# A change to a kernel

A Trainium2 kernel in Tile. Each change is traced through the code before it is run; then its result is given, and at the end why.

## The inputs

From the reference program:

~~~python
D_MODEL = 1024
BATCH = 1
SEQ = 2048
DEPTH = 1
DEC_BATCH = 1
DEC_SEQ = 512
PAST_LEN = 128
N_META = 16
GRID_W = 64
NA_HEADS = 8
NA_HEAD_DIM = 64
NA_WIDTH = NA_HEADS * NA_HEAD_DIM
NA_WIN_ROWS = 8
NA_WIN_COLS = 16
WA_Q_HEADS = 8
WA_KV_HEADS = 2
WA_HEAD_DIM = 64
WA_WIDTH = WA_Q_HEADS * WA_HEAD_DIM
WA_KV_WIDTH = WA_KV_HEADS * WA_HEAD_DIM
WINDOW = 128
BLOCK = 128
T5_BUCKETS = 32
T5_MAX_DIST = 128
RMS_EPS = 1e-6
NEG_INF = -1e30
IN_SIZES = (NA_WIDTH, NA_WIDTH, NA_WIDTH, NA_WIDTH,
            WA_WIDTH, WA_KV_WIDTH, WA_KV_WIDTH, WA_WIDTH,
            D_MODEL, D_MODEL)
IN_WIDTH = sum(IN_SIZES)
kernel_name = 'hybrid_na_window_gqa_encoder'
_drawn_inputs = setup_inputs
def setup_inputs(seed: int = 0) -> dict:
    key = jax.random.key(seed)
    ks = jax.random.split(key, 12)
    nrm = jax.random.normal
    return {
        'x_prompt': nrm(ks[0], (BATCH, SEQ, D_MODEL), jnp.float32),
        'x_sample': nrm(ks[1], (DEC_BATCH, DEC_SEQ, D_MODEL), jnp.float32),
        'meta_tokens': nrm(ks[2], (N_META, D_MODEL), jnp.float32),
        'norm_g': 1.0 + 0.05 * nrm(ks[3], (DEPTH, D_MODEL), jnp.float32),
        'w_in': nrm(ks[4], (DEPTH, D_MODEL, IN_WIDTH), jnp.float32) * D_MODEL ** -0.5,
        'na_rpb': 0.5 * nrm(ks[5], (DEPTH, NA_HEADS, 2 * NA_WIN_ROWS - 1, 2 * NA_WIN_COLS - 1), jnp.float32),
        'sink_logit': nrm(ks[6], (DEPTH, WA_Q_HEADS), jnp.float32),
        'w_proj_a': nrm(ks[7], (DEPTH, NA_WIDTH, D_MODEL), jnp.float32) * NA_WIDTH ** -0.5,
        'w_proj_b': nrm(ks[8], (DEPTH, WA_WIDTH, D_MODEL), jnp.float32) * WA_WIDTH ** -0.5,
        'w_out': nrm(ks[9], (DEPTH, D_MODEL, D_MODEL), jnp.float32) * D_MODEL ** -0.5,
        't5_bias': 0.5 * nrm(ks[10], (T5_BUCKETS, WA_Q_HEADS), jnp.float32),
        'final_g': 1.0 + 0.05 * nrm(ks[11], (D_MODEL,), jnp.float32),
    }
def setup_inputs(seed=0):
    import zlib
    import numpy as np
    out = dict(_drawn_inputs(seed))
    spreads = {}
    factors = {'meta_tokens': 3.479, 'norm_g': 8.0, 'na_rpb': 2.69, 'sink_logit': 8.0, 't5_bias': 3.852}
    for name, (base, spread) in spreads.items():
        noise = np.random.default_rng([zlib.crc32(name.encode()), seed]).standard_normal(out[name].shape)
        drawn = base * np.exp(spread * noise) if base else spread * noise
        out[name] = __import__('jax').numpy.asarray(drawn.astype(out[name].dtype))
    for name, factor in factors.items():
        out[name] = (out[name] * factor).astype(out[name].dtype)
    return out
~~~

## The kernel

This version passes the check below. Parts that the changes do not touch are left out, as marked.

~~~python
from contextlib import ExitStack, nullcontext
from itertools import chain, islice
import concourse.bass as bass
import concourse.tile as tile
from concourse import mybir
from concourse.masks import make_identity
from concourse._compat import with_exitstack
F32 = mybir.dt.float32
F32R = mybir.dt.float32r
I32 = mybir.dt.int32
AF = mybir.ActivationFunctionType
ALU = mybir.AluOpType
PSUM = bass.MemoryType.PSUM
DRAM = bass.MemoryType.DRAM
P = 128
D_MODEL = 1024
KT = D_MODEL // P
N_META = 16
GRID_W = 64
# ... lines 20 to 22 left out
WTOK = 512
# ... lines 24 to 26 left out
CG = ((0, 24), (8, 32), (24, 32), (40, 24))
META_COLS = (8, 24, 40)
# ... lines 29 to 66 left out
def encoder_block(ctx: ExitStack, tc: tile.TileContext, xT, x_end, w_in, w_pa, w_pb, w_o, norm_g, final_g,
# ... lines 68 to 70 left out
    dram = ctx.enter_context(tc.tile_pool(name="dram", bufs=1, space=DRAM))
# ... lines 72 to 74 left out
    qb_d = {(w, p): dt(f"qb{w}{p}", [P, 2, WTOK]) for w in range(NWIN) for p in range(4)}
    ka_d = [dt(f"ka{p}", [P, 2, TOK]) for p in range(4)]
    kam_d = [dt(f"kam{p}", [P, 2, GRID_W]) for p in range(4)]
    kb_d = dt("kb", [P, 2, 2, TOK])
    kbm_d = dt("kbm", [P, 2, 2, EXTRA])
    va_d = [dt(f"va{p}", [2, TOK // GRID_W * 8, 8, P]) for p in range(4)]
    va0_d = [dt(f"va0{p}", [2, P, 6, P]) for p in range(4)]
    vrow_d = [dt(f"vrow{p}", [8, 8, 2, P]) for p in range(4)]
    vb_d = dt("vb", [TOK, 2, P])
    vbm_d = dt("vbm", [N_META, 2, P])
    z_d = {(b, w, p): dt(f"z{b}{w}{p}", [P, WTOK]) for b in "ab" for w in range(NWIN) for p in range(4)}
    pre_d = dt("pre", [P, 4, 7, WTOK])
    wo_d = [dt(f"wo{c}", [P, 2, KT, WTOK]) for c in range(2)]
    g_d = {(b, w, f): dt(f"g{b}{w}{f}", [P, WTOK]) for b in "ab" for w in range(NWIN) for f in range(KT)}
# ... lines 89 to 95 stand in the diff
    ng = const.tile([P, KT], F32, name="ng")
    nc.scalar.dma_start(ng, norm_g)
    fg = const.tile([P, KT], F32, name="fg")
    nc.scalar.dma_start(fg, final_g)
    def f32(ap):
        return ap.bitcast(F32)
    last_move = [None]
    def move(out, in_):
        last_move[0] = nc.sync.dma_start(*(f32(a) if a.dtype == F32R else a for a in (out, in_)))
        return last_move[0]
    def mm3(ps, wh, wl, uh, ul, first, last):
        nc.tensor.matmul(ps, wh, uh, start=first, stop=False)
        nc.tensor.matmul(ps, wh, ul, start=False, stop=False)
        nc.tensor.matmul(ps, wl, uh, start=False, stop=last)
    def rsqrt(small, sq, m, nc_):
        ve, hv, r, t = (small.tile([P, 8], F32, tag=f"rs{i}", name=f"rs{i}")[:m, :nc_] for i in range(4))
        nc.vector.tensor_scalar(ve, sq, 1.0 / D_MODEL, EPS, ALU.mult, ALU.add)
        nc.vector.tensor_scalar(r.bitcast(I32), ve.bitcast(I32), 1, None, ALU.arith_shift_right)
        nc.vector.tensor_scalar(r.bitcast(I32), r.bitcast(I32), -1.0, float(0x5F3759DF), ALU.mult, ALU.add)
        nc.vector.tensor_scalar(hv, ve, -0.5, None, ALU.mult)
        for _ in range(3):
            if nc_ == 1:
                nc.vector.scalar_tensor_tensor(t, r, hv, r, ALU.mult, ALU.mult)
            else:
                nc.vector.tensor_mul(t, r, hv)
# ... lines 121 to 132 stand in the diff
                             ident[:m, None, :m].broadcast_to([m, nc_, m]),
                             r[:m, :, None].broadcast_to([m, nc_, m]))
    def spread(psum, tag, dg, m, nc_):
# ... lines 136 to 141 stand in the diff
    def fetch_w(src):
        raw = wpool.tile([P, KT * P], F32, tag="wraw", name="wraw")
        if len(src.shape) == 3:
            move(raw.rearrange("p (a f) -> p a f", a=2), src.rearrange("a p f -> p a f"))
        else:
            move(raw, src)
        return raw
    def split_part(h, l, r, eng=None):
        nc.scalar.copy(h, r)
        low[0] = (eng or lo_eng[0]).tensor_sub(l, r, f32(h)).ins
    def split_w(raw, engines=()):
        wt = wpool.tile([P, 2, KT * P], F32R, tag="wt", name="wt")
        for i, c in enumerate(range(0, KT * P, 4 * P)):
            split_part(wt[:, 0, c : c + 4 * P], wt[:, 1, c : c + 4 * P], raw[:, c : c + 4 * P], *engines[i : i + 1])
        return wt
    class Weights:
        def __init__(self, srcs):
# ... lines 159 to 161 left out
            self.split(0)
# ... lines 163 to 165 left out
        def split(self, i):
            if i < len(self.srcs):
                self.wt[i] = split_w(self.raw.pop(i))
        def next(self):
# ... lines 170 to 172 left out
            self.split(i + 1)
            return self.wt.pop(i)
    last = ExitStack()
    uxp = last.enter_context(tc.tile_pool(name="uxp", bufs=1, side="right"))
    ev = last.enter_context(tc.tile_pool(name="ev", bufs=4, side="right"))
    UW = WTOK + N_META
    PITCH = WTOK + GRID_W
    def split(out_h, out_l, src, scale=None):
        if scale is None:
            nc.scalar.copy(out_h, src)
            nc.vector.tensor_sub(out_l, src, f32(out_h))
        else:
            nc.scalar.mul(out_h, src, scale)
            nc.vector.scalar_tensor_tensor(out_l, src, scale, f32(out_h), ALU.mult, ALU.subtract)
    def project(wt, u, c0, n, pool, tag):
        ps = pool.tile([P, WTOK], F32, tag=tag, name="mm")
        for k in range(KT):
            s = slice(k * P, (k + 1) * P)
            mm3(ps[:, :n], wt[:, 0, s], wt[:, 1, s], u[0][:, k, c0 : c0 + n], u[1][:, k, c0 : c0 + n],
                k == 0, k == KT - 1)
# ... lines 193 to 200 left out
    def combine(dst, ps, other):
        if other is None:
            nc.scalar.copy(dst, ps)
        else:
            mark[0] = other[0](dst, ps, other[1]).ins
    def put_act(dst, func, ps, other):
        t = ev.tile([P, 2, WTOK], F32, tag="ev", name="eva")[:, 0, :]
# ... lines 208 to 211 left out
        if func == AF.Tanh:
            nc.scalar.activation(t, src, func, scale=0.5)
            nc.vector.tensor_scalar(t, t, 0.5, 0.5, ALU.mult, ALU.add)
# ... lines 215 to 220 left out
        for ps in project(wt, u, 0, WTOK, pool, tag):
# ... lines 222 to 225 left out
    up = sb.enter_context(tc.tile_pool(name="up", bufs=1))
    st = sb.enter_context(tc.tile_pool(name="st", bufs=2))
    ph.enter_context(tc.manual_schedule(engines={mybir.EngineType.PE, mybir.EngineType.SP}))
    ps_mm = ph.enter_context(tc.tile_pool(name="ps_mm", bufs=5, space=PSUM))
    ps_t = ph.enter_context(tc.tile_pool(name="ps_t", bufs=3, space=PSUM))
    def operand(i, shape, name):
        return (up if i < 5 else uxp).tile(shape, F32R, tag=f"u{i}", name=name)
    def prep_last(meta):
        w = NWIN - 1
        uh, ul = (operand(i, [P, KT, PITCH], f"u4{i}") for i in (5, 6))
        us[w] = (uh, ul, us[w][2] if w in us else uxp.tile([P, UW + N_META], F32, tag="rs4", name="rs4")[:, :UW])
        rs = us[w][2]
        for k in range(0, KT, 2):
            rows = xT[k * P : (k + 2) * P]
            xt = ev.tile([P, 2, WTOK], F32, tag="ev", name="xt")
            move(xt, rows[:, w * WTOK : (w + 1) * WTOK].rearrange("(k p) t -> p k t", p=P))
            if meta and k == 0:
                xm = st.tile([P, KT, N_META], F32, tag="xm", name="xm", bufs=1)
                move(xm, xT[:, TOK:].rearrange("(k p) t -> p k t", p=P))
            for j in range(2):
# ... lines 246 to 248 left out
                nc.vector.scalar_tensor_tensor(ul[:, k + j, :WTOK], xt[:, j, :], g, f32(h), ALU.mult, ALU.subtract)
            if meta:
                nc.scalar.activation(xt, xt, AF.Square)
                if k == 0:
                    nc.vector.tensor_add(rs[:, :WTOK], xt[:, 0, :], xt[:, 1, :])
                else:
                    for j in range(2):
                        nc.vector.tensor_add(rs[:, :WTOK], rs[:, :WTOK], xt[:, j, :])
        if not meta:
            return
        t = ev.tile([P, WTOK], F32, tag="t", name="xms", bufs=3)
        a, b = (t[:, i * P : (i + 1) * P].rearrange("p (k m) -> p k m", m=N_META) for i in range(2))
        nc.vector.tensor_mul(a, xm, ng[:, :, None].broadcast_to([P, KT, N_META]))
        mh, ml = uh[:, :, WTOK:UW], ul[:, :, WTOK:UW]
        nc.scalar.copy(mh, a)
        nc.vector.tensor_sub(ml, a, f32(mh))
        nc.scalar.activation(b, xm, AF.Square)
        for n in (4, 2):
            nc.vector.tensor_add(b[:, :n], b[:, :n], b[:, n : 2 * n])
        nc.vector.tensor_add(rs[:, WTOK:], b[:, 0], b[:, 1])
        yield
        sq = st.tile([P, 32], F32, tag="sq", name="sq", bufs=1)[:, :5]
        nc.vector.memset(sq, 1.0)
        v = ps_t.tile([P, WTOK], F32, tag="vt", name="fin_v")
        for c in range(4):
            nc.tensor.matmul(v[:, c : c + 1], rs[:, c * P : (c + 1) * P], ones[:, 0:1], start=True, stop=True)
        nc.tensor.matmul(v[:N_META, 4:5], rs[:, WTOK:], ones[:, 0:1], start=True, stop=True)
        nc.scalar.copy(sq[:, :4], v[:, :4])
        nc.scalar.copy(sq[:N_META, 4:5], v[:N_META, 4:5])
        r = rsqrt(uxp, sq, P, 5)
        dgs = [ev.tile([P, WTOK], F32, tag="t", name="rs_dg", bufs=3) for _ in range(2)]
        diagonal(dgs[0], r[:, :4], P)
        diagonal(dgs[1], r[:N_META, 4:5], N_META)
        yield
        for dg, c0, m, nc_ in (dgs[0], 0, P, 4), (dgs[1], WTOK, N_META, 1):
            nc.scalar.copy(rs[:, c0 : c0 + nc_ * m], spread(ps_t, "vt", dg, m, nc_)[:, : nc_ * m])
        yield
    b11, b12, b21, b22 = range(4)
    def scale(x, kk, j, rss):
        g = ng[:, kk + 4 * (j // 2) : kk + 4 * (j // 2) + 1]
        nc.vector.scalar_tensor_tensor(x, x, g, rss[j % 2], ALU.mult, ALU.mult)
    def part(ops, i, kk, src):
        h = ops[i][:, 0, kk, :]
        nc.scalar.copy(h, src)
# ... lines 293 to 303 left out
    def prep_first(sp, wa, loaded):
        sub = nc.vector.tensor_sub
        tts = sp.tile([P, 2, WTOK], F32, tag="tt", name="tt")
        rss = [sp.tile([P, WTOK], F32, tag=f"rs{i}", name=f"rsp{i}") for i in range(2)]
        xs = [st.tile([P, 4, WTOK], F32, tag="x0", name="x0", bufs=1)]
# ... lines 309 to 318 left out
        for i, eng in ((1, nc.gpsimd), (0, nc.vector)):
            for j in (i, 2 + i):
                for kk in (0, 2):
                    sq = ev.tile([P, 2, WTOK], F32, tag="ev", name="sq")
                    nc.scalar.activation(sq, xs[j][:, kk : kk + 2], AF.Square)
                    if j == i and kk == 0:
                        eng.tensor_add(rss[i], sq[:, 0, :], sq[:, 1, :])
                    else:
                        for y in range(2):
                            eng.tensor_add(rss[i], rss[i], sq[:, y, :])
        yield
        v = ps_t.tile([P, WTOK], F32, tag="vt", name="fin_v")
        for i in range(2):
            for c in range(4):
                nc.tensor.matmul(v[:, 4 * i + c : 4 * i + c + 1], rss[i][:, c * P : (c + 1) * P], ones[:, 0:1],
                                 start=True, stop=True)
        r = rsqrt(uxp, v[:, :8], P, 8)
        dgs = [ev.tile([P, WTOK], F32, tag="t", name="rs_dg", bufs=3) for _ in range(2)]
        for i in range(2):
            diagonal(dgs[i], r[:, 4 * i : 4 * i + 4], P)
        yield
        for i in range(2):
            nc.scalar.copy(rss[i], spread(ps_t, "vt", dgs[i], P, 4))
        yield
        ops = operands(wa)
        for kk in range(4):
            x = [t[:, kk] for t in xs]
            t1, t3, t2, t4 = x[b12], tts[:, 0, :], tts[:, 1, :], x[b21]
            with after_mark():
                scale(x[b12], kk, b12, rss)
                scale(x[b22], kk, b22, rss)
                sub(t3, x[b22], x[b12])
            yield
            with after_mark():
                scale(x[b11], kk, b11, rss)
# ... lines 354 to 356 left out
            yield
            with after_mark():
                sub(t2, x[b22], t1)
                part(ops, 3, kk, t1)
                scale(x[b21], kk, b21, rss)
            yield
            with after_mark():
                part(ops, 2, kk, t2)
                part(ops, 1, kk, x[b21])
                sub(t4, x[b21], t2)
            yield
# ... lines 368 to 397 stand in the diff
                move(x0[:, 2 * half : 2 * half + 2],
# ... lines 399 to 409 stand in the diff
                scale(x[j], kk, j, rss)
            nc.vector.tensor_sub(tt[:, 0], x[b22], x[b12])
            nc.vector.tensor_sub(x[b12], x[b12], x[b11])
            nc.vector.tensor_sub(tt[:, 1], x[b22], x[b12])
            t4 = ev.tile([P, 2, WTOK], F32, tag="ev", name="t4")[:, 0]
            nc.vector.tensor_sub(t4, x[b21], tt[:, 1])
            yield
            move(pre_d[:, kk, 0:4], x0)
            move(pre_d[:, kk, 4:6], tt)
            move(pre_d[:, kk, 6], t4)
            yield
    def prep_end():
        t = st.tile([P, 4, WTOK], F32R, tag="x0", name="wos", bufs=1)
        for c in range(2):
            for k in range(KT):
# ... lines 425 to 432 left out
    def prep_second(sp, wa):
        ts = []
        def load(kk):
# ... lines 436 to 438 left out
            ts.append(t)
# ... lines 440 to 442 left out
        x3 = st.tile([P, 4, WTOK], F32, tag="x0", name="x0", bufs=1)
        yield
        ops = operands(wa)
        for kk in range(4):
            for i, j in (4, 3), (0, 0), (3, 1), (2, 4), (1, 2):
                with after_mark():
                    part(ops, i, kk, ts[kk][:, j])
# ... lines 450 to 460 left out
    def later(steps, fn, *args):
        queue.append([steps, fn, args])
    def tick():
# ... lines 464 to 467 left out
        for _, fn, args in due:
            fn(*args)
    def put_q(br, w, p, ps, other):
        src = ps
        if other is not None:
            src = ev.tile([P, WTOK], F32, tag="t", name="tq", bufs=3)
            combine(src, ps, other)
        e = ev.tile([P, 2, WTOK], F32R, tag="ev", name="evq")
# ... lines 476 to 480 left out
        split(hi, lo, src)
# ... lines 482 to 485 left out
    def put_k(br, w, p, src):
        e = ev.tile([P, 2, WTOK], F32R, tag="ev", name="evk")
        split(e[:, 0, :], e[:, 1, :], src, 0.125)
        ws = slice(w * WTOK, (w + 1) * WTOK)
# ... lines 490 to 494 left out
    km = st.tile([P, 2, GRID_W], F32R, tag="km", name="km", bufs=1)
    def put_k_meta(br, p, src):
        c0, n = (META_COLS[0], len(META_COLS)) if br == "a" else (0, 1)
        if p == 0:
            nc.vector.memset(f32(km), 0.0)
        hi, lo = (km[:, i, c0 : c0 + n * N_META].rearrange("p (n m) -> p n m", m=N_META) for i in range(2))
        split(hi, lo, src[:, None, :].broadcast_to([P, n, N_META]), 0.125)
# ... lines 502 to 506 left out
    def transposed(dst, src, nch, n):
        tp = ps_t.tile([P, WTOK], F32, tag="vt", name="vt")
        for c in range(nch):
            nc.tensor.transpose(tp[:n, c * P : (c + 1) * P], src[:, c * P : c * P + n], ident)
        tv = tp[:n, : nch * P].rearrange("p (c g f) -> p c g f", g=2, f=64)
        dv = dst[:n, :, :nch].rearrange("p g c (h f) -> p c g h f", h=2)
        split(dv[:, :, :, 0, :], dv[:, :, :, 1, :], tv)
    def put_v_blocks(br, w, p, t):
        e = ev.tile([P, 2, WTOK], F32R, tag="ev", name="evv").rearrange("p i t -> p (i t)")
        ev4 = e.rearrange("p (b i f) -> p b i f", i=2, f=32)
        h, l = ev4[:, :, 0], ev4[:, :, 1]
        for x in range(2) if br == "a" else ():
            c = slice(x * 256, (x + 1) * 256)
# ... lines 520 to 522 left out
        nc.scalar.copy(h, f32(l))
# ... lines 524 to 526 left out
    def store_v_blocks(br, w, p, e, q):
        rows, g, f0 = slice(32 * q, 32 * q + 32), q // 2, q % 2 * 32
        for x in range(2):
# ... lines 530 to 533 left out
            else:
                c0 = 64 * x + f0
# ... lines 536 to 539 left out
        vn = ev.tile([P, 2, 4, P], F32R, tag="ev", name="vn")
# ... lines 541 to 617 left out
    def alone(f, wt, held):
        w = NWIN - 1
        u = us[w]
        rs = u[2]
# ... lines 622 to 632 left out
        for c0, n in (0, 256), (256, 272):
# ... lines 634 to 675 left out
        yield dict(x1=x1, p6=x2[:, :, lo], p5=x2[:, :, hi], p7=x3,
                   p4=x4[:, :, lo], p3=x4[:, :, hi])
    def sides_first(raws, x1):
        ss = [t[:, i] for t in (ev.tile([P, 2, WTOK], F32, tag="ev", name="s") for _ in range(2)) for i in range(2)]
        steps = sides(raws, x1, ss, nc.vector, None)
# ... lines 681 to 686 left out
        for kk in range(4):
# ... lines 688 to 692 left out
    def bank(name):
        return ps_mm.tile([P, WTOK], F32, tag="mm", name=name)
# ... lines 695 to 707 left out
    def pairs(pp, wa, wb, fs, a, x, raw1, ahead, at, opening):
        u = us[wa]
        add = nc.vector.tensor_add
        tail = None
        def close(f1, f2, x, a, e, u2):
# ... lines 713 to 715 left out
            store(f1, wb, e, (add, u2))
        def step(j, place):
            if (j, place) in at:
                next(ahead)
        lag[0] = 2
        raws = [fetch_pair(pp, fs[1], raw1)]
        for j, (f1, f2) in enumerate(fs):
            end = j + 1 == len(fs)
            step(j, 0)
            pool = ev if end else pp[1]
# ... lines 726 to 729 left out
            if j + 2 < len(fs):
                raws.append(fetch_pair(pp, fs[j + 2]))
# ... lines 732 to 734 left out
            if end:
                opening()
                g, b = bank("pg"), bank("pb")
# ... lines 738 to 740 left out
            e = bank("pe")
            product(e, x["p5"], u[3], True)
            if not end:
                with tc.issue_after(copied[0]):
                    nxt = sides_next(pp, raws.pop(0))
# ... lines 746 to 748 left out
            if not end:
                store(f2, wb, e, (add, u3))
                tail = (f1, f2, x, a, e, u2)
                x = nxt
        def last_sum():
            add(u2, e, u2)
            store(f1, wb, b, (add, u2))
        return (lambda: store(f2, wb, e, (add, u3)), lambda: store(f2, wa, g, (add, u3)), last_sum)
    def beside(fs, raws, wts, own, wa, steps, at):
        held = [own, None if own is None else []]
# ... lines 759 to 761 left out
        at = list(at)
        q = 0
        for i, f in enumerate(fs):
            if i:
                wts.append(split_w(raws[i + 1]))
                if i + 3 < len(ws):
                    raws.append(fetch_w(w_in[ws[i + 3]]))
            for _ in alone(f, wts[i], held):
# ... lines 770 to 776 left out
                while at and at[0] <= q:
                    at.pop(0)
                    next(steps)
                tick()
        for r in steps:
# ... lines 782 to 785 left out
        a = begin(both[0][0], wa, wts[-1], us[wa], ev)
        with tc.issue_after(copied[0]):
            for _ in steps:
# ... lines 789 to 795 left out
    def start_w(fs):
# ... lines 797 to 799 left out
        raws.append(fetch_w(w_in[fs[1]]))
        raws.append(fetch_w(w_in[fs[2]]))
        yield
        wts.append(split_w(raws[1]))
        raws.append(fetch_w(w_in[fs[3]]))
        yield
    def pass_(wa, a, first, raw1, ahead, extra, opening):
        with ExitStack() as pp:
            pool = [pp.enter_context(tc.tile_pool(name=f"p{i}", bufs=1, reuse_waits="tile")) for i in range(3)]
            return pairs(pool, wa, wa + 1, both, a, first.send(pool[2]), raw1, ahead, extra, opening)
    w0 = start_w(firsts)
    raws, wts = next(w0)
    own = prep_last(True)
    next(own)
    with tc.tile_pool(name="sp", bufs=1, reuse_waits="tile") as sp:
        loaded = []
        steps = prep_first(sp, 0, loaded)
        next(w0)
        next(steps)
        next(w0)
        loaded.append(last_move[0])
# ... lines 821 to 827 stand in the diff
    raws, wts = opened
    next(w0)
    with tc.tile_pool(name="sp", bufs=1, reuse_waits="tile") as sp:
        steps = prep_second(sp, 2)
        next(steps)
        for fn in finals:
            fn()
        next(w0)
        begun = beside(rest, raws, wts, None, 2, steps, range(1, 25, 3))
    srcs = [w_in[f] for f in range(GA, 42)]
    for w in range(NWIN):
        srcs += [x[f : f + 2] for x in (w_pa, w_pb) for f in range(0, KT, 2)]
        if w < NWIN - 1:
            srcs += [w_o[f] for f in range(KT)]
# ... lines 842 to 846 left out
    finals = pass_(2, *begun, prep_end(), [(j + (i != 1), i) for j in range(2 * KT) for i in (1, 0, 2)], open_weights)
# ... lines 848 to 850 left out
    def scores_max(s, n, bias):
        nm = at.tile([P, 1], F32, tag="nm", name="nm", bufs=8)
        nc.vector.tensor_tensor_reduce(s[:, :n], s[:, :n], bias, -1.0, 3.0e38, ALU.add, ALU.min, nm)
        return nm
    def sums_of():
        return at.tile([P, 2], F32, tag="sm", name="sm", bufs=8)
    def exps(out, s, nm, sm):
        nc.scalar.activation(out, s, AF.Exp, bias=nm, scale=-1.0, accum_out=sm)
# ... lines 859 to 862 left out
    def normalise(out, pr, rd, on_act=False):
        if on_act:
            nc.scalar.mul(out, pr, rd)
        else:
            nc.vector.tensor_scalar(out, pr, rd, None, ALU.mult)
    def y_split(br, w, p, y32, eng=nc.gpsimd):
# ... lines 869 to 871 left out
        nc.scalar.copy(yh[:, p, :], y32)
        eng.tensor_sub(yl[:, p, :], y32, f32(yh[:, p, :]))
    turn = [0]
    def unit_a(w, p, h, g, sh):
# ... lines 876 to 880 left out
        c0, C = CG[g]
        n = R * C
        nb, kb = C // 8, R * 8
        hs = slice(64 * h, 64 * h + 64)
        qs = slice(g * P, (g + 1) * P)
        if g == 0 and h == 0:
            q = sh["q"] = ld.tile([P, 2, 2, WTOK], F32R, tag="q", name="q")
            move(q.rearrange("p h i t -> p h (i t)"), qa_d[w, p].rearrange("(h d) j x -> (d j) h x", h=2))
        if g == 0 and h == 1:
            z = sh["z"] = ld.tile([P, WTOK], F32, tag="z", name="z")
            move(z, z_d["a", w, p])
        if g == 0:
            kd = sh["kd"] = ld.tile([P, R, GRID_W], F32R, tag="kd", name="kd")
            move(kd[:, 1:, :].rearrange("p r c -> p (r c)"),
                 ka_d[p][hs].rearrange("d i t -> (d i) t")[:, t0 : t0 + nt])
            move(kd[:, 0, :], kam_d[p][hs].rearrange("d i t -> (d i) t"))
            v = sh["v"] = ld.tile([P, 8, P], F32R, tag="v", name="v", bufs=3)
# ... lines 898 to 903 left out
            b = sh["b"] = ld.tile([P, a_kind_width(2)], F32, tag="ba", name="ba")
            move(b[:, : a_kind_width(kind)], bias_a[kind][2 * p + h])
        q, kd, v, z, bias = (sh.get(x) for x in ("q", "kd", "v", "z", "b"))
        yield
        if g == 0 and h == 0:
            sh["y"] = at.tile([P, WTOK], F32, tag="y32", name="y32")
        y32 = sh["y"]
# ... lines 911 to 914 left out
        nc.tensor.matmul(sv, q[:, h, 0, qs], kd[:, :, c0 : c0 + C], start=True, stop=False)
        nc.tensor.matmul(sv, q[:, h, 1, qs], kd[:, :, c0 : c0 + C], start=False, stop=True)
# ... lines 917 to 923 left out
        if w == 0:
# ... lines 925 to 928 left out
            m0 = META_COLS[(0, 0, 1, 2)[g]] - c0
# ... lines 930 to 940 left out
        for i, (x, _) in enumerate(blocks):
# ... lines 942 to 947 left out
        if g == 1:
            sh["o"] = ps_o.tile([P, WTOK], F32, tag="o", name="oa")
# ... lines 950 to 969 left out
    def unit_b(w, gh, n, i, sh):
# ... lines 971 to 973 left out
        gs = slice(64 * gh, 64 * gh + 64)
# ... lines 975 to 977 left out
        qs = slice(n * P, (n + 1) * P)
        if n == 0 and i == 0:
            v = sh["v"] = ld.tile([P, (thi - tlo) // P, P], F32R, tag="v", name="vb", bufs=3)
            move(v, vb_d[tlo:thi, gh, :].rearrange("(b p) f -> p b f", p=P))
        if n == 0 and i == 0:
            q = sh["q"] = ld.tile([P, 2, 2, WTOK], F32R, tag="q", name="q")
            for j in range(2):
                move(q[:, j], qb_d[w, p + j].rearrange("(h d) i t -> (d i) h t", h=2))
            bt = sh["b"] = ld.tile([P, 2, 2, EXTRA + 3 * P + N_META], F32, tag="ba", name="bb")
# ... lines 987 to 989 left out
        if n == 0 and first:
            bt0 = sh["b0", i] = ld.tile([P, 2, EXTRA + 2 * P + N_META], F32, tag="b0", name="bb0")
            move(bt0[:, :, : EXTRA + 2 * P], bias_b0[p])
            move(bt0[:, 0, EXTRA + 2 * P :], bias_b0[p][:, 0, :N_META])
        if n == 2:
            z = sh["z", i] = ld.tile([P, WTOK], F32, tag="z", name="z")
            move(z, z_d["b", w, p])
        if i == 0:
            kt = sh["k"] = ld.tile([P, 2, EXTRA + 3 * P + N_META], F32R, tag="kd", name="kbt")
# ... lines 999 to 1002 left out
        kt, q, z = sh["k"], sh["q"][:, i], sh.get(("z", i))
        yield
        if n == 0:
            sh["y", i] = at.tile([P, WTOK], F32, tag="y32", name="y32")
        y32 = sh["y", i]
        bt = sh["b0", i] if first else sh["b"][:, i]
        prs = at.tile([P, 2 * HALF], F32, tag="pr", name="prs", bufs=3)
        cols = slice(HALF - ncol, HALF), slice(HALF, HALF + ncol)
# ... lines 1011 to 1014 left out
        for h in range(2):
# ... lines 1016 to 1018 left out
            ks = slice(N_META * (1 - h), N_META * (1 - h) + ncol)
            nc.tensor.matmul(s[:, :ncol], q[:, h, qs], kt[:, 0, ks], start=True, stop=False)
            nc.tensor.matmul(s[:, :ncol], q[:, h, qs], kt[:, 1, ks], start=False, stop=True)
            nm = scores_max(s, ncol, bt[:, h, ks])
# ... lines 1023 to 1028 left out
        slots = [("k", j) for j in range(nbk)] + [("m", 0)]
        parts = []
        c0 = 6 * ((2 * n + i) % 2)
        for half in range(0, len(slots), 2):
            tp = ps_p.tile([P, WTOK], F32, tag="tp", name="tp")
            part = slots[half : half + 2]
            nk = sum(1 for t, _ in part if t == "k")
            for m, (t, j) in enumerate(part):
                c = 2 * m * P
                if t == "k":
                    for h in range(2):
                        nc.tensor.transpose(tp[:, c + h * P : c + (h + 1) * P],
                                            prs[:, k0[h] + j * P : k0[h] + (j + 1) * P], ident)
                else:
                    nc.tensor.transpose(tp[: 2 * N_META, c : c + P], prs[:, HALF - N_META : HALF + N_META], ident)
            if nk:
                x = slice(c0 + 2 * half, c0 + 2 * half + 2 * nk)
                tb = tp[:, : nk * 2 * P].rearrange("p (b t) -> p b t", t=P)
                nc.scalar.copy(ph_[:, x], tb)
                nc.vector.tensor_sub(pl_[:, x], tb, f32(ph_[:, x]))
            for m, (t, j) in enumerate(part):
                c = slice(2 * m * P, 2 * (m + 1) * P)
                if t == "k":
                    x = slice(c0 + 2 * (half + m), c0 + 2 * (half + m) + 2)
                    parts.append((j, *(t[:, x].rearrange("p b t -> p (b t)") for t in (ph_, pl_))))
                else:
                    pm = pms[(2 * n + i) % 2]
                    tm = tp[:32, c.start : c.start + P]
                    nc.scalar.copy(pm[0:32], tm)
                    nc.vector.tensor_sub(pm[32:64], tm, f32(pm[0:32]))
                    nc.scalar.copy(pm[64:96], f32(pm[0:32]))
        yield
        o = ps_o.tile([P, WTOK], F32, tag="o", name="ob")
        for m, (j, hi, lo) in enumerate(parts):
            vb = sh["v"][:, (b0 - tlo) // P + j, :]
# ... lines 1064 to 1070 left out
        nc.scalar.copy(ol, o[64:128, : 2 * P])
        for h in range(2):
            hs = slice(64 * h, 64 * h + 64)
            nc.vector.tensor_add(y32[hs, qs], o[:64, h * P : (h + 1) * P], ol[:, h * P : (h + 1) * P])
        if n == 3:
            eng = nc.vector if w == NWIN - 1 and gh else nc.gpsimd
            eng.tensor_mul(y32, y32, z)
            y_split("b", w, p, y32, eng)
        yield
    pools = {}
    def last_gates():
        w = NWIN - 1
        for f in range(GA, 42):
            wt = weights.next()
# ... lines 1085 to 1092 stand in the diff
        move(t, src)
        return t
    def dense_pa(w):
        yh, yl = ys["a", w]
        for f in range(KT):
            if f % 2 == 0:
                wt = weights.next()
            sg = gated("sga", g_d["a", w, f])
            ps = ps_d.tile([P, WTOK], F32, tag="d", name="psa")
            for k in range(4):
                s = slice((4 * (f % 2) + k) * P, (4 * (f % 2) + k + 1) * P)
                mm3(ps, wt[:, 0, s], wt[:, 1, s], yh[:, k, :], yl[:, k, :], k == 0, k == 3)
                if k % 2:
                    yield
            ta = acc["t", w, f] = pools["m"].tile([P, WTOK], F32, tag=f"mh{f}", name="ta")
            nc.vector.tensor_mul(ta, ps, sg)
    def dense_pb(w):
        yh, yl = ys["b", w]
        acc["m", w] = []
        for f in range(KT):
            if f % 2 == 0:
                wt = weights.next()
            sg = gated("sgb", g_d["b", w, f])
            ps = ps_d.tile([P, WTOK], F32, tag="d", name="psb")
            for k in range(4):
                s = slice((4 * (f % 2) + k) * P, (4 * (f % 2) + k + 1) * P)
                mm3(ps, wt[:, 0, s], wt[:, 1, s], yh[:, k, :], yl[:, k, :], k == 0, k == 3)
                if k % 2:
                    yield
            nc.vector.tensor_mul(sg, ps, sg)
            nc.gpsimd.tensor_add(sg, sg, acc["t", w, f])
            mh, ml = (pools["m"].tile([P, WTOK], F32R, tag=f"m{i}{f}", name=f"m{i}") for i in "hl")
            acc["m", w].append((mh, ml))
            nc.scalar.copy(mh, sg)
# ... lines 1127 to 1134 stand in the diff
            ps = ps_d.tile([P, WTOK], F32, tag="d", name="pso")
            for k in range(KT):
                s = slice(k * P, (k + 1) * P)
                mm3(ps, wt[:, 0, s], wt[:, 1, s], *acc["m", w][k], k == 0, k == KT - 1)
                if k % 2:
                    yield
            hT = acc["h", w, f] = pools["m"].tile([P, WTOK], F32, tag="hT", name="hT", bufs=8)
            nc.vector.tensor_add(hT, ps, x)
            nc.scalar.activation(x, hT, AF.Square)
            nc.scalar.mul(hT, hT, fg[:, f : f + 1])
            if f == 0:
                nc.gpsimd.tensor_copy(ssq, x)
# ... lines 1147 to 1158 stand in the diff
            hT = acc["h", w, f]
            with tc.issue_after(low[0]):
                nc.gpsimd.tensor_mul(hT, hT, rbs)
            dst = outT_s if w == 0 else outT_p
            c0 = 0 if w == 0 else (w - 1) * WTOK
            move(dst[f * P : (f + 1) * P, c0 : c0 + WTOK], hT)
            yield
    def finish_end():
        w = NWIN - 1
        tl = ctx.enter_context(tc.tile_pool(name="tl", bufs=1, reuse_waits="tile"))
        halves = [[tl.tile([P, KT, WTOK], F32R, tag=f"wo{i}{c}", name=f"wo{i}") for i in "hl"] for c in range(2)]
        wo = [(c, i, slice(k, k + 4)) for c in range(2) for k in (0, 4) for i in range(2)]
        fr = tl.tile([P, D_MODEL], F32, tag="fr", name="fr")
        hs = [tl.tile([P, D_MODEL], F32, tag=f"h{b}", name="h") for b in range(4)]
        small = pools["d"].tile([P, WTOK], F32, tag="rbs", name="sqe", bufs=1)
        banks = [0]
        def bank(name):
            pool, tag = (ps_d, "d") if banks[0] % 4 > 1 else (ps_s, "s")
            banks[0] += 1
            return pool.tile([P, WTOK], F32, tag=tag, name=name)
        def load(n):
            for _ in range(n):
                c, i, ks = wo.pop(0)
                move(halves[c][i][:, ks], wo_d[c][:, i, ks])
        yh, yl = ys["b", w]
        ms = []
        for f0 in range(0, KT, 2):
            wt = weights.next()
            pss, sgs = [bank("psb") for _ in range(2)], []
            for k0 in (0, 2):
                for i, ps in enumerate(pss):
                    f = f0 + i
                    if k0 == 0:
                        sgs.append((pools["d"].tile([P, WTOK], F32, tag="sg", name="sgb", bufs=3) if f < 3 else
                                    tl.tile([P, WTOK], F32, tag="sg", name="sgb", bufs=3)))
                        move(sgs[i], g_d["b", w, f])
                    for k in (k0, k0 + 1):
                        s = slice((4 * i + k) * P, (4 * i + k + 1) * P)
                        mm3(ps, wt[:, 0, s], wt[:, 1, s], yh[:, k, :], yl[:, k, :], k == 0, k == 3)
                    if k0:
                        sg = sgs[i]
                        nc.vector.tensor_mul(sg, ps, sg)
                        nc.vector.tensor_add(sg, sg, acc["t", w, f])
                        mh, ml = (pools["m"].tile([P, WTOK], F32R, tag=f"m{x}{f}", name=f"m{x}") for x in "hl")
                        ms.append((mh, ml))
                        nc.scalar.copy(mh, sg)
                        nc.vector.tensor_sub(ml, sg, f32(mh))
                load(1)
# ... lines 1207 to 1220 stand in the diff
        for c in range(2):
# ... lines 1222 to 1238 stand in the diff
                move(out_e[ts, cs], h[:, cs])
    def with_fill(main, fill):
        for _ in main:
            yield
            next(fill, None)
        for _ in fill:
            yield
    def phases(w, br):
        if br == "a":
            if w == 0:
                yield from islice(gates, GATES_A)
            else:
                yield from dense_pb(w - 1)
                yield from dense_out(w - 1, range(0, 4))
        elif w == 0:
            yield from gates
            open_dense()
            yield from dense_pa(0)
# ... lines 1257 to 1263 stand in the diff
    gates = last_gates()
    COUNT = {("a", 0): GATES_A, ("b", 0): 80 - GATES_0 - GATES_A - HELD, ("b", NWIN - 1): 30}
    units = []
    for w in range(NWIN):
        for p in range(4):
            sh = {}
            units += [("a", w, unit_a(w, p, h, g, sh), 1) for h in range(2) for g in range(4)]
        for gh in range(2):
            sh = {}
            units += [("b", w, unit_b(w, gh, n, i, sh), 2) for n in range(4) for i in range(2)]
    yp = ctx.enter_context(tc.tile_pool(name="yp", bufs=1, reuse_waits="tile"))
    attn = ExitStack()
    ld = attn.enter_context(tc.tile_pool(name="ld", bufs=2, reuse_waits="tile"))
    at = attn.enter_context(tc.tile_pool(name="at", bufs=2, reuse_waits="tile"))
# ... lines 1278 to 1284 left out
    ps_s = ctx.enter_context(tc.tile_pool(name="ps_s", bufs=2, space=PSUM))
    ps_p = ctx.enter_context(tc.tile_pool(name="ps_p", bufs=3, space=PSUM))
    ps_o = ctx.enter_context(tc.tile_pool(name="ps_o", bufs=1, space=PSUM))
    ps_d = ctx.enter_context(tc.tile_pool(name="ps_d", bufs=2, space=PSUM))
# ... lines 1289 to 1292 left out
    with tc.manual_schedule(engines={E.PE}):
# ... lines 1294 to 1302 left out
        for _ in islice(gates, GATES_0 - 4):
# ... lines 1304 to 1306 left out
        for _ in islice(gates, 4):
# ... lines 1308 to 1313 left out
        for i in range(N):
            br, w, _, weight = units[i]
# ... lines 1316 to 1335 left out
        for _ in dense:
# ... lines 1337 to 1343 left out
def _layout(x_prompt, x_sample, meta_tokens, norm_g, w_in, na_rpb, sink_logit, w_proj_a, w_proj_b, w_out,
# ... lines 1345 to 1357 left out
    out["norm_g"] = a["norm_g"][0].reshape(KT, P).T
    out["final_g"] = a["final_g"].reshape(KT, P).T
# ... lines 1360 to 1363 left out
    for kind, w in enumerate((0, 1, 2, 4)):
        rows, i0, k0, kr = a_window(w)
        i = i0 + d
        rs = np.clip(i - 4, 0, rows - 8)
        krow = k0 + np.arange(kr)
        row_ok = (krow[None] >= rs[:, None]) & (krow[None] < rs[:, None] + 8)
        ri = np.clip(krow[None] - i[:, None] + 7, 0, 14)
        pieces = []
        for g in (0, 1, 3):
            c0, C = CG[g]
            j = 16 * g + j16
            cs = np.clip(j - 8, 0, GRID_W - 16)
            kc = c0 + np.arange(C)
            col_ok = (kc[None] >= cs[:, None]) & (kc[None] < cs[:, None] + 16)
# ... lines 1378 to 1394 left out
    kk = np.arange(3 * P)
# ... lines 1396 to 1406 left out
def kernel(**inputs):
# ... lines 1408 to 1415 left out
    for name in _INS:
        a = laid[name]
        arrays[f"in_{name}_dram"] = a
        args.append(nc.dram_tensor(f"in_{name}_dram", a.shape, _mybir.dt.from_np(a.dtype), kind="ExternalInput").ap())
    for i, (shape, dtype) in enumerate(_OUTS):
        t = _mybir.dt.from_np(_np.dtype(dtype))
        args.append(nc.dram_tensor(f"out_{i}_dram", shape, t, kind="ExternalOutput").ap())
# ... lines 1423 to 1427 left out
~~~

## The check

Each version is built for the chip and then run in the instruction-level simulator with its race detector on. The run must end, and the outputs must be finite and agree with the reference within bounds. A version can fail by a data race, a semaphore race, a deadlock, NaN or inf, wrong values, a read of memory that it has not written, or a refusal by the build. The simulator fills memory that was never written with NaN and refuses most reads of bytes that still belong to an earlier tile. Tile gives a tile its slot at its first write; tiles of one tag take their slots in the order in which the code first writes them, while other ready work may be reordered; a deadlock over slots is found when the kernel is built. The race detector takes semaphore waits and drains, with what follows from them, as order. Queue order serves between TensorE's matmuls and transposes, except in the row-tile case below; on another engine it does not order a compute instruction's write after an earlier compute instruction's read, whatever the distance. It also counts as data races, when nothing orders them, two engines on one PSUM bank and 32-partition quadrant, reads included; two matmuls from different row tiles of one tiling mode into one bank and quadrant; and two Pool instructions in which different Q7 cores both read or both write the same 16 partitions, the cores being counted from each operand's start partition. A wait on an engine's compute instruction covers its earlier compute instructions. Most reads of SBUF or PSUM bytes last written under another tensor's name are refused, padding included.

## Change 1, to the kernel above

~~~diff
--- before.py
+++ after.py
@@ -89,7 +89,8 @@
     const = ctx.enter_context(tc.tile_pool(name="const", bufs=1))
     ident = const.tile([P, P], F32, name="ident")
     make_identity(nc, ident)
-    ones = const.tile([P, P], F32, name="ones")
+    ones_r = const.tile([P, P], F32R, name="ones")
+    ones = ones_r.bitcast(F32)
     nc.vector.memset(ones, 1.0)
     warm = const.tile([P, 1], F32, name="warm")
     nc.scalar.activation(warm, ones[:, 0:1], AF.Silu)
@@ -121,12 +122,6 @@
                 nc.vector.tensor_mul(t, t, r)
             nc.vector.scalar_tensor_tensor(r, t, 1.5, r, ALU.add, ALU.mult)
         return r
-    def sums(ssq, c0, m, nc_, psum, tag):
-        v = psum.tile([P, WTOK], F32, tag=tag, name="fin_v")
-        for c in range(nc_):
-            nc.tensor.matmul(v[:m, c : c + 1], ssq[:, c0 + c * m : c0 + (c + 1) * m], ones[:, 0:1],
-                             start=True, stop=True)
-        return v[:m, :nc_]
     def diagonal(dg, r, m):
         nc_ = r.shape[1]
         nc.vector.tensor_mul(dg[:m, : nc_ * m].rearrange("p (c n) -> p c n", n=m),
@@ -136,6 +131,26 @@
         rb = psum.tile([P, WTOK], F32, tag=tag, name="rs_rb")
         for c in range(nc_):
             nc.tensor.matmul(rb[:, c * P : c * P + m], ones[:m, :], dg[:m, c * m : c * m + m], start=True, stop=True)
+        return rb
+    def sums_parts(small, h, l, psum, tag):
+        v = psum.tile([P, WTOK], F32, tag=tag, name="fin_v")
+        nc.tensor.matmul(v, ones_r, h, start=True, stop=False)
+        nc.tensor.matmul(v, ones_r, l, start=False, stop=True)
+        sq = small.tile([P, 8], F32, tag="rs4", name="rs4")[:, :4]
+        for c in range(4):
+            piece = v[:, c * P : (c + 1) * P]
+            nc.vector.tensor_tensor_reduce(piece, piece, ident, 1.0, 0.0, ALU.mult, ALU.add, sq[:, c : c + 1])
+        return sq
+    def diagonal_parts(small, dh, dl, r):
+        rh, rl = (small.tile([P, 8], F32R, tag=f"rs{i}", name=f"rs{i}")[:, :4] for i in (5, 6))
+        nc.scalar.copy(rh, r)
+        nc.vector.tensor_sub(rl, r, f32(rh))
+        diagonal(dh, f32(rh), P)
+        diagonal(dl, f32(rl), P)
+    def spread_parts(psum, tag, dh, dl):
+        rb = psum.tile([P, WTOK], F32, tag=tag, name="rs_rb")
+        nc.tensor.matmul(rb, ones_r, dh, start=True, stop=False)
+        nc.tensor.matmul(rb, ones_r, dl, start=False, stop=True)
         return rb
     wpool = ctx.enter_context(tc.tile_pool(name="wpool", bufs=2))
     lo_eng, low = [nc.vector], [None]
@@ -368,30 +383,31 @@
         yield "last"
         last_operands(ops, ((5, xs[b21]), (6, xs[b22])))
     def prep_ahead(w):
-        x0 = st.tile([P, 4, WTOK], F32, tag="x0", name="xa", bufs=1)
-        x = x0[:, 2:4]
+        x0 = st.tile([P, 4, WTOK], F32R, tag="x0", name="xa", bufs=1)
+        x = f32(x0[:, 2:4])
         for n in range(KT):
             k, i = n // 2 * 2, n % 2
             move(x, xT[k * P : (k + 2) * P, (w + i) * WTOK : (w + i + 1) * WTOK].rearrange("(k p) t -> p k t", p=P))
             yield
-            acc = x0[:, i]
+            acc = f32(x0[:, i])
             nc.scalar.activation(x, x, AF.Square)
             if n < 2:
                 nc.gpsimd.tensor_add(acc, x[:, 0, :], x[:, 1, :])
             else:
                 for j in range(2):
                     nc.gpsimd.tensor_add(acc, acc, x[:, j, :])
-            yield
-        v = ps_t.tile([P, WTOK], F32, tag="vt", name="fin_v")
+            if n == KT - 1:
+                for j in range(2):
+                    split(x0[:, 2 + j], x0[:, j], f32(x0[:, j]))
+            yield
         for i in range(2):
-            for c in range(4):
-                nc.tensor.matmul(v[:, 4 * i + c : 4 * i + c + 1], x0[:, i, c * P : (c + 1) * P], ones[:, 0:1],
-                                 start=True, stop=True)
-        r = rsqrt(uxp, v[:, :8], P, 8)
-        dgs = [ev.tile([P, WTOK], F32, tag="t", name="rs_dg", bufs=3) for _ in range(2)]
+            r = rsqrt(uxp, sums_parts(uxp, x0[:, 2 + i], x0[:, i], ps_t, "vt"), P, 4)
+            diagonal_parts(uxp, x0[:, i], x0[:, 2 + i], r)
+        yield
+        rss = []
         for i in range(2):
-            diagonal(dgs[i], r[:, 4 * i : 4 * i + 4], P)
-        yield
+            rss.append(ev.tile([P, WTOK], F32, tag="t", name=f"rsa{i}", bufs=3))
+            nc.scalar.copy(rss[i], spread_parts(ps_t, "vt", x0[:, i], x0[:, 2 + i]))
         for kk in range(4):
             x0 = st.tile([P, 4, WTOK], F32, tag="x0", name="xa", bufs=1)
             for half in range(2):
@@ -399,11 +415,6 @@
                      xT[(kk + 4 * half) * P : (kk + 4 * half + 1) * P, w * WTOK : (w + 2) * WTOK]
                      .rearrange("p (i t) -> p i t", t=WTOK))
             yield
-            if kk == 0:
-                rss = []
-                for i in range(2):
-                    rss.append(ev.tile([P, WTOK], F32, tag="t", name=f"rsa{i}", bufs=3))
-                    nc.scalar.copy(rss[i], spread(ps_t, "vt", dgs[i], P, 4))
             x = [x0[:, j] for j in range(4)]
             tt = ev.tile([P, 2, WTOK], F32, tag="ev", name="tt")
             for j in range(4):
@@ -821,7 +832,7 @@
         next(steps)
         zero_rows()
         begun = beside(firsts, raws, wts, (own, (9, 14)), 0, steps, [2, 20, 27, *(28 + 27 * i // 10 for i in range(16))])
-    steps = [(0, 1), *((n, i) for n in range(1, KT) for i in (0, 1)), (KT, 0), (9, 0), (9, 1),
+    steps = [(0, 1), *((n, i) for n in range(1, KT) for i in (0, 1)), (KT, 0), (KT, 2), (9, 1),
              *((j, i) for j in range(10, 18) for i in ((0, 2) if j % 2 == 0 else (1,)))]
     w0, opened = start_w(rest), []
     finals = pass_(0, *begun, prep_ahead(2), dict(zip(steps[:-1], steps[:-1])), lambda: opened.extend(next(w0)))
@@ -1085,8 +1096,8 @@
             yield from gate(w, f, wt, us[w], ps_d, "d")
     def open_dense():
         last.close()
-        pools["m"] = ctx.enter_context(tc.tile_pool(name="mp", bufs=1, side="right", reuse_waits="tile"))
-        pools["d"] = ctx.enter_context(tc.tile_pool(name="dn", bufs=2, side="right", reuse_waits="tile"))
+        for i, name, bufs in ("d", "dn", 2), ("m", "mp", 1):
+            pools[i] = ctx.enter_context(tc.tile_pool(name=name, bufs=bufs, side="right", reuse_waits="tile"))
     acc = {}
     def gated(name, src):
         t = pools["d"].tile([P, WTOK], F32, tag="sg", name=name, bufs=3)
@@ -1127,8 +1138,8 @@
             nc.gpsimd.tensor_sub(ml, sg, f32(mh))
     def dense_out(w, fs):
         if fs[0] == 0:
-            acc["s", w] = pools["d"].tile([P, WTOK], F32, tag="ssq", name="ssq", bufs=1)
-        ssq = acc["s", w]
+            acc["s", w] = pools["d"].tile([P, WTOK], F32R, tag="ssq", name="ssq", bufs=1)
+        ssq = f32(acc["s", w])
         for f in fs:
             wt = weights.next()
             x = gated("xres", xT[f * P : (f + 1) * P, w * WTOK : (w + 1) * WTOK])
@@ -1147,12 +1158,17 @@
             else:
                 nc.gpsimd.tensor_add(ssq, ssq, x)
     def dense_fin(w):
-        r = rsqrt(pools["d"], sums(acc["s", w], 0, P, 4, ps_d, "d"), P, 4)
-        dg = pools["d"].tile([P, WTOK], F32, tag="rbs", name="rs_dg", bufs=1)
-        diagonal(dg, r, P)
+        small, sl = pools["d"], acc["s", w]
+        sh = small.tile([P, WTOK], F32R, tag="rbs", name="ssh", bufs=1)
+        nc.scalar.copy(sh, f32(sl))
+        nc.vector.tensor_sub(sl, f32(sl), f32(sh))
+        yield
+        r = rsqrt(small, sums_parts(small, sh, sl, ps_d, "d"), P, 4)
+        dg = small.tile([P, WTOK], F32R, tag="rbs", name="rs_dg", bufs=1)
+        diagonal_parts(small, dg, sl, r)
         for _ in range(5):
             yield
-        rb = spread(ps_d, "d", dg, P, 4)
+        rb = spread_parts(ps_d, "d", dg, sl)
         rbs = pools["d"].tile([P, WTOK], F32, tag="rbs", name="rbs", bufs=1)
         nc.scalar.copy(rbs, rb)
         for f in range(KT):
@@ -1207,14 +1223,17 @@
         move(fr, final_row)
         for b in range(4):
             move(hs[b], x_end[b * P : (b + 1) * P])
-        def out(ps, b, c, ks):
+        def out(ps, b, c, ks, x=slice(0, WTOK)):
             wh, wl = halves[c]
             ts = slice(b * P, (b + 1) * P)
             for k in ks:
                 mh, ml = ms[k]
-                nc.tensor.matmul(ps, mh[:, ts], wh[:, k, :], start=k == 0, stop=False)
-                nc.tensor.matmul(ps, mh[:, ts], wl[:, k, :], start=False, stop=False)
-                nc.tensor.matmul(ps, ml[:, ts], wh[:, k, :], start=False, stop=k == KT - 1)
+                nc.tensor.matmul(ps, mh[:, ts], wh[:, k, x], start=k == 0, stop=False)
+                nc.tensor.matmul(ps, mh[:, ts], wl[:, k, x], start=False, stop=False)
+                nc.tensor.matmul(ps, ml[:, ts], wh[:, k, x], start=False, stop=k == KT - 1)
+        def residual(ps, h, sq):
+            nc.vector.tensor_add(h, h, ps)
+            nc.scalar.activation(ps, h, AF.Square, accum_out=sq)
         begun = [bank("pse") for _ in range(2)]
         for b in range(2):
             out(begun[b], b, 0, range(KT - 2))
@@ -1222,17 +1241,26 @@
             cs = slice(c * WTOK, (c + 1) * WTOK)
             for b in range(4):
                 ts = slice(b * P, (b + 1) * P)
-                h, sq = hs[b], small[:, 4 * b : 4 * b + 3]
+                h, sq = hs[b], small[:, 4 * b : 4 * b + 4]
                 ahead = bool(begun)
-                ps = begun.pop(0) if ahead else bank("pse")
-                out(ps, b, c, range(KT - 2 if ahead else 0, KT))
-                nc.vector.tensor_add(h[:, cs], h[:, cs], ps)
-                nc.scalar.activation(ps, h[:, cs], AF.Square, accum_out=sq[:, c : c + 1])
+                if (b, c) == (3, 1):
+                    for i in range(2):
+                        x = slice(i * 2 * P, (i + 1) * 2 * P)
+                        ps = bank("pse")[:, : 2 * P]
+                        out(ps, b, c, range(KT), x)
+                        residual(ps, h[:, WTOK + x.start : WTOK + x.stop], sq[:, 1 + 2 * i : 2 + 2 * i])
+                        if i == 0:
+                            nc.vector.tensor_add(sq[:, 0:1], sq[:, 0:1], sq[:, 1:2])
+                    sq = sq[:, 0:4:3]
+                else:
+                    ps = begun.pop(0) if ahead else bank("pse")
+                    out(ps, b, c, range(KT - 2 if ahead else 0, KT))
+                    residual(ps, h[:, cs], sq[:, c : c + 1])
                 if c == 0:
                     nc.vector.tensor_mul(h[:, cs], h[:, cs], fr[:, cs])
                     continue
-                nc.vector.tensor_add(sq[:, 2:3], sq[:, 0:1], sq[:, 1:2])
-                r = rsqrt(pools["d"], sq[:, 2:3], P, 1)
+                nc.vector.tensor_add(sq[:, 0:1], sq[:, 0:1], sq[:, 1:2])
+                r = rsqrt(pools["d"], sq[:, 0:1], P, 1)
                 nc.scalar.mul(h[:, :WTOK], h[:, :WTOK], r)
                 move(out_e[ts, :WTOK], h[:, :WTOK])
                 nc.vector.scalar_tensor_tensor(h[:, cs], h[:, cs], r, fr[:, cs], ALU.mult, ALU.mult)
@@ -1257,7 +1285,7 @@
         else:
             yield from dense_out(w - 1, range(4, 8))
             pa = dense_pa(w)
-            yield from islice(pa, 3)
+            yield from islice(pa, 2)
             yield from with_fill(pa, dense_fin(w - 1))
     GATES_0, GATES_A, HELD = 8, 40, 5
     LAST = 4
~~~

### Trace

1. The hunks in order.
 - const: `ones` becomes a bitcast of `ones_r` (F32R, [128,128]), same bytes.
 - `sums` is removed. `sums_parts` is added (one bank `v`, tag "rs4" in `small`), with `diagonal_parts` (tags "rs5", "rs6") and `spread_parts` (one bank).
 - `prep_ahead`: `x0` becomes F32R. Squares are split in place into hi (`x0[:, 2+i]`) and lo (`x0[:, i]`); then sums, rsqrt and diagonals run per `i`, with `small` = `uxp`. The spread moves ahead of the `kk` loop.
 - `steps`: (9,0) becomes (KT,2).
 - `open_dense`: the order of pools "mp" and "dn" is swapped.
 - `dense_out`: `ssq` is F32R, accumulated through an F32 view.
 - `dense_fin`: the split goes into "rbs" and `sl`, with one more yield.
 - `finish_end`: the last (b, c) is cut into two 256-column halves, and the `small` slice has 4 columns.
 - `phases`: islice 3 becomes 2.

2. `ones_r`. `nc.vector.memset(ones, 1.0)` writes all 128x128 through the F32 view. Tile and view are one tensor, so both the F32R matmuls and the old F32 matmuls read written bytes. 1.0 needs no rounding. Closed.

3. Operands of `sums_parts`. `matmul(v, ones_r, h)` has K=128, M=128, N=512, exactly one 2 KiB bank. The second matmul accumulates with `start=False`. Row m, column t then holds the sum over partitions for token t. Each `tensor_tensor_reduce(piece, piece, ident, ...)` takes one PSUM input and one SBUF input, writes fp32 back to the same PSUM piece, and accumulates the diagonal into `sq[:, c]`. The Trainium skill's PSUM page allows one PSUM tensor input per VectorE instruction and 4-byte writes. In-place element order is the same for input and output. Legal, and the value is the sum for token c*128+m.

4. `diagonal_parts`. `rh` = round(r) and `rl` = r - rh. `diagonal(dh, f32(rh), P)` fills all 512 columns of `dh`, ident times r, and every value is either 0 or the rounded part. `spread_parts` then gives r[t] on all partitions. Values hold.

5. In-place reuse in `prep_ahead`. At n = 7 the two adds finish `x0[:, 0]` and `x0[:, 1]` on Pool; `split(x0[:, 2+j], x0[:, j], f32(x0[:, j]))` follows, ACT then DVE, with dependencies tracked on `x0`. For i = 0, the matmuls read `x0[:, 2]` and `x0[:, 0]` before `diagonal_parts` overwrites them; the write depends on the rsqrt, which depends on those matmuls. i = 1 uses slices 3 and 1. Closed. The `x0` tile of kk = 0 waits for the spreads' matmuls, which are now issued before it. Closed.

6. Yields in `prep_ahead`: 2 per trip for n = 0..7, one after the diagonals, then 2 per kk trip, before and after. The count stays 16 + 1 + 8, so the length of `steps` still matches; only one place moved.

7. Tags of `small` = `uxp`, whose `bufs=1`. `rsqrt` takes "rs0" to "rs3". `sums_parts` asks for `small.tile([P, 8], F32, tag="rs4", name="rs4")`. Is "rs4" free in `uxp`? `prep_last` has `us[w] = (uh, ul, us[w][2] if w in us else uxp.tile([P, UW + N_META], F32, tag="rs4", name="rs4")[:, :UW])`. The same pool holds the same tag, with one slot. That older tile is the reciprocal-root row of window NWIN-1, written from `nc.vector.tensor_add(rs[:, :WTOK], ...)` under `own = prep_last(True)`, before `prep_ahead(2)` runs in `pass_(0, ...)`.

8. Is the older tile dead by then? Its readers: `alone` binds `u = us[w]` with `w = NWIN - 1` and `rs = u[2]`. It is called from `beside(firsts, ...)` and again from `beside(rest, raws, wts, None, 2, ...)`, which is traced after `pass_(0, ...)`. `prep_last` with `w in us` keeps `us[w][2]` for a later call, and `last_gates` passes `us[w]` to `gate`. The operands of the last window are x times g only (from `ng` in `prep_last`), so every projection of that window needs `rs` afterwards. The lines inside `alone` that apply `rs` are left out, but the binding and the kept tuple show that the tile serves beyond `pass_(0)`.

9. What does one slot do? Tile gives the slot at first write, and a release depends on all accessors of the older tile. The new `sq` tile's first write is the `tensor_tensor_reduce` of i = 0 in `prep_ahead(2)`. It needs the release of the window's `rs`, whose last accessors lie in the later `beside(rest, ...)` and the gates. Those accessors combine PSUM results of matmuls traced later.

10. Could other work overtake and free the slot? PE runs under `manual_schedule(engines={PE, SP})`, so its matmuls keep code order. The PE order holds `sums_parts` of i = 0, `spread_parts` for both `i`, then the rest of `pass_(0)`, then the matmuls of `alone` for `rest`. `spread_parts` reads `x0[:, 0]`, made by `diagonal_parts` from `r`, which is made from `sq`. `sq` cannot be written before the slot is free, so PE stops at the spread. The `alone` matmuls come after it, and the last readers of `rs` never become ready. The cycle is: `sq` write -> release of `rs` -> readers in `alone` -> PE matmuls -> `spread_parts` -> `sq` write. Nothing on the page breaks it.

11. Sizes do not matter here: [P, 8] and [P, 544] share one slot sized to the larger. A data overwrite is not the first symptom, since the slot is not handed over while accessors remain.

12. `dense_fin`: `small` is "dn", which has two slots per tag and, in the printed lines, no other "rs4". "rbs" with bufs=1 is taken in turn by `ssh`, `rs_dg` and `rbs`. `ssh` is last read by the sums matmul, and `dg` is written after it; `dg` is last read by the spread, and `rbs` is written from that bank. `sl` is rewritten by `diagonal` after both sums matmuls. Closed.

13. `finish_end`, b = 3, c = 1: i = 0 covers h[:, 512:768] with accumulation into column 1, then column 0 += column 1. i = 1 covers 768:1024 into column 3. `sq[:, 0:4:3]` is columns 0 and 3, and their sum gives the full square. Slices 4b..4b+3 are disjoint up to column 15. Each half bank opens with `start` at k = 0. Closed.

14. `open_dense` and islice(2): pool order changes addresses, and with them which earlier tiles' users each tile waits for. `dense_pa` still runs before the fill, one part earlier, which balances the new yield of `dense_fin`. Closed.

15. Weighing: every value path checked holds. The one fault is the tag "rs4" in `uxp`, shared by a statistics tile and the long-lived `rs` of the last window. It is independent of timing, since PE order is fixed, and should be met while the kernel is built, as a slot deadlock. A stale read of another tile's bytes would be the next candidate if the slot were handed over. The forecast is a deadlock.

Verdict before the run: it deadlocks (chance of passing: 5 in 100).

### Result

The version deadlocked.

~~~text
DeadlockException: Deadlock detected!
Tile rs4_3041 (needed by I-3042, InstCustomDveAnt from kernel.py::142) is waiting for a slot of tag 'rs4' (without tag= or offset=, a tile's tag is its name) of pool 'uxp' (bufs=1); all of that tag's slots are held by rs4_293.
Tile s3_3250 (needed by I-3268, InstTensorTensor from kernel.py::684) is waiting for a slot of tag 's' of pool 'p0' (bufs=3); all of that tag's slots are held by s0_3247, s1_3248, s2_3249.
Tile xa_3213 (needed by I-3214, InstDMACopy from kernel.py::105) is waiting for a slot of tag 'x0' of pool 'st' (bufs=1); all of that tag's slots are held by xa_1702.
If the tiles on a line above must be live at the same time, raise bufs= for their tag or give some of them another tag.
  line 1451, in kernel: with _tile.TileContext(nc, schedule_with_timeline_sim=True) as tc:
~~~

## Trying a fix

Steps 7 to 10 found this fault: rs4_3041, from `sums_parts`, waits in `uxp` for rs4_293, the last window's long-lived `rs`. The lines for s3_3250 and xa_3213 likely follow from it. The statistics need a tag with short-lived tiles; `rs5` provides one without another slot.

~~~diff
--- before.py
+++ after.py
@@ -137,5 +137,5 @@
         nc.tensor.matmul(v, ones_r, h, start=True, stop=False)
         nc.tensor.matmul(v, ones_r, l, start=False, stop=True)
-        sq = small.tile([P, 8], F32, tag="rs4", name="rs4")[:, :4]
+        sq = small.tile([P, 8], F32, tag="rs5", name="sqp")[:, :4]
         for c in range(4):
             piece = v[:, c * P : (c + 1) * P]
~~~

In each round `sq` is last read when `rsqrt` forms `ve`, before `rh` first takes `rs5`. The next round's `sq` waits only for the copy, subtraction and diagonal that use `rh`, none of which needs a later matmul. In `dn` the same order holds. No slot is added, so the space total cannot grow. The remaining risk is a second fault hidden behind the deadlock, in the earlier spread, `dense_fin` or left-out lines. Chance of passing: 84 in 100.

The patched version was refused by the build.

~~~text
DOES NOT COMPILE: [INTERNAL_ERROR] [NCC_INLA001] Unhandled exception with message: === BIR verification failed ===
Reason: Instruction output is consumed by FP32r matmult I-3039 but is not rounded to FP32r
Instruction: I-1703
Opcode: DMACopy
Instruction Source: (DMACopy: I-1703)Source Kernel "kernel:"File "kernel.py",line 105
Output index: 0
Argument AP:
Access Pattern: [[2048,128],[512,2],[1,512]]
Offset: 1024
Memory Location: {xa_1702}@SB<0,125152>(128x8192)#Internal DebugInfo: <xa_1702||[128, 4, 512]>
[cut]
~~~

### A second try, on top of the first

The run shows the first fault gone: no slot deadlock is reported, and another fault that it hid now shows. The build message, cut at its end, says that DMACopy I-1703 writes xa_1702 unrounded while FP32r matmul I-3039 consumes it. Offset 1024 with 2 by 512 elements is `x0[:, 2:4]`: the raw load by `move` in `prep_ahead`. `split` later rounds those bytes, but the refusal still counts the earlier writer of that tile. The change set this off by making `x0` F32R and splitting in place. `dense_fin` repeats it, since Pool fills `ssq` through F32; the memset of `ones_r` likely counts too. Each FP32r operand needs a tile written only with rounded output. Taking a second tile of the same tag, after a short copy of the sums, needs no new slot.

~~~diff
--- before.py
+++ after.py
@@ -92,5 +92,5 @@
     ones_r = const.tile([P, P], F32R, name="ones")
     ones = ones_r.bitcast(F32)
-    nc.vector.memset(ones, 1.0)
+    nc.vector.tensor_scalar(ones_r, ident, 0.0, 1.0, ALU.mult, ALU.add)
     warm = const.tile([P, 1], F32, name="warm")
     nc.scalar.activation(warm, ones[:, 0:1], AF.Silu)
@@ -384,11 +384,11 @@
         last_operands(ops, ((5, xs[b21]), (6, xs[b22])))
     def prep_ahead(w):
-        x0 = st.tile([P, 4, WTOK], F32R, tag="x0", name="xa", bufs=1)
-        x = f32(x0[:, 2:4])
+        x0 = st.tile([P, 4, WTOK], F32, tag="x0", name="xa", bufs=1)
+        x = x0[:, 2:4]
         for n in range(KT):
             k, i = n // 2 * 2, n % 2
             move(x, xT[k * P : (k + 2) * P, (w + i) * WTOK : (w + i + 1) * WTOK].rearrange("(k p) t -> p k t", p=P))
             yield
-            acc = f32(x0[:, i])
+            acc = x0[:, i]
             nc.scalar.activation(x, x, AF.Square)
             if n < 2:
@@ -398,6 +398,11 @@
                     nc.gpsimd.tensor_add(acc, acc, x[:, j, :])
             if n == KT - 1:
+                sqs = []
                 for j in range(2):
-                    split(x0[:, 2 + j], x0[:, j], f32(x0[:, j]))
+                    sqs.append(ev.tile([P, WTOK], F32, tag="t", name=f"sqa{j}", bufs=3))
+                    nc.gpsimd.tensor_copy(sqs[j], x0[:, j])
+                x0 = st.tile([P, 4, WTOK], F32R, tag="x0", name="xr", bufs=1)
+                for j in range(2):
+                    split(x0[:, 2 + j], x0[:, j], sqs[j])
             yield
         for i in range(2):
@@ -1139,6 +1144,6 @@
     def dense_out(w, fs):
         if fs[0] == 0:
-            acc["s", w] = pools["d"].tile([P, WTOK], F32R, tag="ssq", name="ssq", bufs=1)
-        ssq = f32(acc["s", w])
+            acc["s", w] = pools["d"].tile([P, WTOK], F32, tag="ssq", name="ssq", bufs=1)
+        ssq = acc["s", w]
         for f in fs:
             wt = weights.next()
@@ -1159,8 +1164,10 @@
                 nc.gpsimd.tensor_add(ssq, ssq, x)
     def dense_fin(w):
-        small, sl = pools["d"], acc["s", w]
+        small = pools["d"]
+        sq = small.tile([P, WTOK], F32, tag="sg", name="sqs", bufs=3)
+        nc.gpsimd.tensor_copy(sq, acc["s", w])
+        sl = small.tile([P, WTOK], F32R, tag="ssq", name="ssl", bufs=1)
         sh = small.tile([P, WTOK], F32R, tag="rbs", name="ssh", bufs=1)
-        nc.scalar.copy(sh, f32(sl))
-        nc.vector.tensor_sub(sl, f32(sl), f32(sh))
+        split(sh, sl, sq)
         yield
         r = rsqrt(small, sums_parts(small, sh, sl, ps_d, "d"), P, 4)
~~~

The raw loads, squares and sums now stay in F32 tiles, and every printed writer of the new operands gives F32R output. Each second tile waits only for the copies out of the first, and each temporary is free once `split` has read it, with no matmul in between. The slots of `t`, `x0`, `sg` and `ssq` keep their counts and sizes. Remaining risks are slot pressure from left-out users of `t` and a further refusal that the cut message hides. Chance of passing: 77 in 100.

The patched version passed the check.

The first try ran the retag alone, and the deadlock was gone. The hunks of the second try were run only together, and nothing ran on a chip. The two patches together cure both faults, giving up the in-place split for extra copies. By the printed code the sums' matmuls in `prep_ahead` read rounded bytes in the refused form too, so its second tile there meets the build's check and changes no value. "Each FP32r operand needs a tile written only with rounded output" is too broad: `move` fills `q` and `kd` through F32 views, and the first version passed. That the memset "likely counts too" was a guess, and "`dense_fin` repeats it" is not shown either: the printed message names only the load into `xa_1702`.

## Why change 1 failed

Tile's rule, shown by the first message: tiles of one tag share `bufs` slots, and a slot passes on only after its holder's accessors. Before the change, `prep_ahead` kept its sums in a `ps_t` bank and took only `rs0` to `rs3` from `uxp`.

The build's rule, shown by the second: an earlier unrounded load of an input (here `xT`) into an operand's tile is refused, even where rounded bytes replace it. Before, `prep_ahead` used F32 matmuls.

On a chip. The build stops while the instructions are being ordered, so no program exists and nothing reaches a chip.

The trace in hindsight. Steps 7 to 10 decided the deadlock. Step 10's full cycle is the trace's reconstruction, since the lines in `alone` that apply `rs` are left out.

Step 15 is false in "The one fault": the first try's run showed a refusal over rounding. Step 5 closed the in-place reuse on order and bytes alone, without asking who else writes an F32R operand's tile.

Step 6 is false in its count: "2 per kk trip" and "16 + 1 + 8". Each kk trip has three yields, after the loads, after `t4` and after the moves to `pre_d`, so the count is 16 + 1 + 12 = 29, before the change and after it. That equals the 29 places of `steps[:-1]`, so its conclusion, that the length still matches and one place moved, stands.

Step 5 also has a false detail: at n = 7 both adds go into `x0[:, 1]`, and `x0[:, 0]` was finished at n = 6. The order it argues from is not affected. Step 12's "two slots per tag" is only the default of "dn": `sg` has three, and `ssq` and `rbs` have one.

The first result agrees with step 11: the slot was not handed over. The patched version ran the code of step 13 unchanged and passed. Steps 2, 5 and 12 passed only with their lines changed, so the forms they argue for are not proven.

To carry over. When a helper takes a new tag from a pool passed as an argument, look up that tag in every pool it is called with, and check that no accessor of a holder in a one-slot pool waits, through data or a fixed engine order, for the new tile's first write. When a tile becomes an F32R matmul operand, list its writers too, the ones later overwritten included.
